# A change to a kernel

A Trainium2 kernel in raw Bass. Each change is traced through the code before it is run; then its result is given, and at the end why.

## The inputs

From the reference program:

~~~python
D_MODEL = 2048
BATCH = 1
SEQ = 512
DEPTH = 1
MEM_LEN = 256
HEAD_DIM = 128
N_CONV_GROUPS = 4
CONV_W = N_CONV_GROUPS * HEAD_DIM
CONV_K = 31
N_FOX_HEADS = 8
FOX_W = N_FOX_HEADS * HEAD_DIM
N_MEM_HEADS = 4
MEM_W = N_MEM_HEADS * HEAD_DIM
MIX_W = CONV_W + FOX_W + MEM_W
Q_BLOCK = 128
EPS = 1e-6
FORGET_BIAS_INIT = 2.0
SPLITS = (
    CONV_W,
    2 * CONV_W,
    3 * CONV_W,
    3 * CONV_W + FOX_W,
    3 * CONV_W + 2 * FOX_W,
    3 * CONV_W + 3 * FOX_W,
    3 * CONV_W + 3 * FOX_W + N_FOX_HEADS,
    3 * CONV_W + 4 * FOX_W + N_FOX_HEADS,
    3 * CONV_W + 4 * FOX_W + N_FOX_HEADS + MEM_W,
)
D_IN = 3 * CONV_W + 4 * FOX_W + N_FOX_HEADS + 2 * MEM_W
CHUNK = 64
MIX_WIDTH = D_MODEL
ATT_WIDTH = MIX_WIDTH // 2
HG_WIDTH = MIX_WIDTH - ATT_WIDTH
ATT_HEAD_DIM = 128
ATT_HEADS = ATT_WIDTH // ATT_HEAD_DIM
ATT_LEFT_CHUNKS = 8
ATT_BAND = ATT_LEFT_CHUNKS + 1
MAX_REL = 128
HG_EXPAND = 128
HG_HEADS = HG_WIDTH // HG_EXPAND
HG_KDIM = HG_EXPAND
def setup_inputs(seed=0):
    out = dict(first_inputs(seed))
    for name, value in second_inputs(seed + 1).items():
        if name != "x":
            out[name + "_2"] = value
    return out
def setup_inputs(seed=0):
    import zlib
    import numpy as np
    out = dict(_drawn_inputs(seed))
    spreads = {}
    factors = {'norm_g': 2.717,
     'mem_norm_g': 8.0,
     'b_f': 52.144,
     'conv_b': 7.751,
     'conv_ln_g': 5.496,
     'conv_ln_b': 8.0,
     'b_ada_2': 5.746,
     'q_norm_g_2': 8.0,
     'k_norm_g_2': 8.0,
     'rel_bias_2': 2.972,
     'lower_bounds_2': 2.842}
    for name, (base, spread) in spreads.items():
        noise = np.random.default_rng([zlib.crc32(name.encode()), seed]).standard_normal(out[name].shape)
        drawn = base * np.exp(spread * noise) if base else spread * noise
        out[name] = __import__('jax').numpy.asarray(drawn.astype(out[name].dtype))
    for name, factor in factors.items():
        out[name] = (out[name] * factor).astype(out[name].dtype)
    return out
~~~

## The kernel

This version passes the check below. Parts that the changes do not touch are left out, as marked.

~~~python
from contextlib import ExitStack
import concourse.bass as bass
from concourse import mybir
ALU = mybir.AluOpType
ACT = mybir.ActivationFunctionType
AX_X = mybir.AxisListType.X
F32 = mybir.dt.float32
F32R = mybir.dt.float32r
BF16 = mybir.dt.bfloat16
U16 = mybir.dt.uint16
P = 128
D = 2048
KT = D // P
S = 512
QT = S // P
MEM = 256
MT = MEM // P
# ... lines 18 to 29 left out
ADA_PIECE = D // 2
# ... lines 31 to 39 left out
PHASES = {
    "quad": (1, 4),
    "xnorm": (1, 0),
    "conv": (2, 2),
    "flog": (1, 1),
    "msum": (1, 0),
    "mem": (4, 2),
# ... lines 47 to 75 left out
        self.sem, self.base, self.per = sem, {}, {}
# ... lines 77 to 80 left out
    def at(self, phase, i, k):
        return self.per[phase] * i + (1 + self.base[phase] + k)
class Order:
    def __init__(self, eng, sem):
        self.eng, self.sem, self.n = eng, sem, 0
# ... lines 86 to 97 left out
def build(nc, wt, ada, bias, xT, memT, pw, cols_d, consts_d, starts_d, masks_d, spill, c_row, cum_rows, out):
    ctx = ExitStack()
    with ctx:
        def sb(name, shape, dt=F32, stack=ctx):
            return stack.enter_context(nc.sbuf_tensor(name, shape, dt))
        def sem(name):
            return ctx.enter_context(nc.semaphore(name))
        act_hi = sb("act_hi", [P, KT, S], F32R)
        act_lo = sb("act_lo", [P, KT, S], F32R)
        with ExitStack() as early:
            sb("early_pad", [P, 4, S], F32, early)
            mem_hi = sb("mem_hi", [P, KT, MEM], F32R, early)
        Y = sb("Y", [P, KT, S])
        raw = sb("raw", [P, 2, D])
        w_hi = sb("w_hi", [P, 2, D], F32R)
        w_lo = sb("w_lo", [P, 2, D], F32R)
# ... lines 114 to 129 left out
        wk = sb("wk", [P, 4, S])
# ... lines 131 to 136 left out
        mkv = sb("mkv", [P, 2, NMEMH, MEM])
        ada_ring = mkv[:, :, :, :].rearrange("p a h m -> p a (h m)")
        with ExitStack() as early:
            mem_raw = sb("mem_raw", [P, KT, MEM], F32, early)
        with ExitStack() as early:
            mem_lo = sb("mem_lo", [P, KT, MEM], F32R, early)
        mem_total, mem_norm = ssq_b[:, 0:MEM], ssq_b[:, MEM:2 * MEM]
# ... lines 144 to 148 left out
        c_all = sb("c_all", [P, D], F32, first)
# ... lines 150 to 154 left out
        tp2 = sb("tp2", [P, 2, 1280], F32, second)
        bt = sb("bt", [P, 2 * P + 1], F32, second)
        second.close()
        third = ExitStack()
        hqk = sb("hqk", [P, 2, S], F32, third)
        hq, hk, stage2 = hqk[:, 0, :], hqk[:, 1, :], hqk
        hb = sb("hb", [P, S], F32, third)
        heb = sb("heb", [P, S], F32, third)
        hqd = sb("hqd", [P, S], F32, third)
        hkd = sb("hkd", [P, S], F32, third)
        hz = sb("hz", [P, 2, S], F32, third)
        hd = sb("hd", [P, 2, S], F32, third)
        hvT = sb("hvT", [P, S], F32, third)
        hvn = sb("hvn", [P, QT, P], F32, third)
        hkn = sb("hkn", [P, QT, P], F32, third)
        hA = sb("hA", [P, QT, P], F32, third)
        hS = sb("hS", [P, NCH - 1, P], F32, third)
        starts = sb("starts", [P, S], F32, third)
        third.close()
        ps_p = ctx.enter_context(nc.psum_tensor("ps_p", [P, 2, S], F32))
        ps_s = ctx.enter_context(nc.psum_tensor("ps_s", [P, 2, S], F32))
        ps_t = ctx.enter_context(nc.psum_tensor("ps_t", [P, 2, S], F32))
        ps_o = ctx.enter_context(nc.psum_tensor("ps_o", [P, S], F32))
        ps_x = ctx.enter_context(nc.psum_tensor("ps_x", [P, S], F32))
# ... lines 179 to 184 stand in the diff
        first_split = sem("first_split")
        quad_done = sem("quad_done")
        s_x = [sem(f"s_x{n}") for n in range(4)]
        s_raw = [sem("s_raw0"), sem("s_raw1")]
        s_ada = [sem("s_ada0"), sem("s_ada1")]
        s_stage = [sem("s_stage0"), sem("s_stage1")]
        s_bias = sem("s_bias")
        s_pw = sem("s_pw")
        s_store = [sem("s_store0"), sem("s_store1")]
        w_hi_done = sem("w_hi_done")
        w_split = sem("w_split")
        proj_done = sem("proj_done")
        evac = [sem("evac0"), sem("evac1")]
        mem_split = sem("mem_split")
        moving = sem("moving")
        moving_hi = sem("moving_hi")
        conv_in = sem("conv_in")
        conv_out = sem("conv_out")
        ada_used = sem("ada_used")
        sqs = sem("sqs")
        mem_high = sem("mem_high")
        mem_sq = sem("mem_sq")
        mem_added = sem("mem_added")
        sq_x = sem("sq_x")
# ... lines 209 to 218 left out
        value_ready = Count(sem("value_ready"), mem=1, memh=1, fox=1, att=1, hg=1)
        heads_full = Count(sem("heads_full"), memh=1, fox=1, att=1, hg=1)
        heads_done = Count(sem("heads_done"), memh=1, fox=1, att=1, hg=1)
        gates = dict(quad=2, conv=1, flog=2, memh=1, fox=1, gate=4, att=1, hg=3)
        gate_in = Count(sem("gate_in"), quad=2, conv=1, flog=1, memh=1, fox=1, gate=4)
# ... lines 224 to 226 left out
        side_full = Count(sem("side_full"), xnorm=1, msum=1, mem=1, cums=1, fox=1, gate=2,
                     norm2=1, att=3, hg=3)
        side_free = Count(sem("side_free"), xnorm=1, msum=1, mem=1, cums=1, fox=1, gate=2,
# ... lines 230 to 267 left out
        credited = [w_hi_done, w_split, proj_done, *evac, moving, moving_hi] + [
            c.sem for c in (
                qk_ready, scores_full, scores_free, max_ready, exp_done, probs_ready, probsT_full,
                probsT_ready, value_ready, heads_full, heads_done, gate_in, gate_soft, gate_log, gate_sig,
                side_full, side_free, side_in, ln_ready, ln_soft, ln_log, ln_sig, pw_in, pw_full,
# ... lines 273 to 284 left out
        def tile_no(phase, i, j):
            return PHASES[phase][1] * i + (TILE0[phase] + j)
        def half(phase, i, j):
            return PHASES[phase][1] // 2 * i + (TILE0[phase] + j) // 2
        def slot(phase, j):
            return (TILE0[phase] + j) % 2
        def loop(eng, phase, body, peel=0, head=0, order=None):
            n = PHASES[phase][0]
            def once(i):
                if order is not None:
                    order.again()
                body(i)
                if order is not None:
                    order.settle()
            if order is not None:
                order.settle()
            for i in range(head):
                once(i)
            if n - peel - head > 1:
                with eng.Fori(head, n - peel) as i:
                    once(i)
            else:
                peel = n - head
            for i in range(n - peel, n):
                once(i)
# ... lines 310 to 327 stand in the diff
                    return
                sp.wait_ge(w_split, t + ahead)
                s = (TILE0[phase] + j + ahead) % 2
                sp.dma_start(raw[:, s, :], wt[t + ahead]).then_inc(s_raw[s], 16)
            load("quad", 0, 0, 2)
            for g in (2, 3):
                sp.dma_start(Y[:, 4 * g:4 * g + 4, :], xT[:, 4 * g:4 * g + 4, :]).then_inc(s_x[g], 16)
            load("quad", 0, 0)
            sp.dma_start(consts[:, :], consts_d).then_inc(s_const, 16)
            sp.dma_start(masks[:, :, :], masks_d).then_inc(s_const, 16)
            for n in range(4):
                sp.dma_start(mem_raw[:, 4 * n:4 * n + 4, :], memT[:, 4 * n:4 * n + 4, :]).then_inc(s_mem[n], 16)
            for j in range(1, 4):
                load("quad", 0, j)
            loop(sp, "conv", lambda i: [load("conv", i, j) for j in range(2)])
            load("flog", 0, 0)
            loop(sp, "mem", lambda i: [load("mem", i, j) for j in range(2)])
            loop(sp, "memh", lambda i: [load("memh", i, j) for j in range(2)])
            sp.wait_ge(value_ready.sem, value_ready.at("memh", 3, 1))
            sp.wait_ge(scores_full.sem, scores_full.at("memh", 3, 2))
            def ada_piece(g, slot):
                if isinstance(g, int) and g >= ADA_PIECES:
                    return
                if not isinstance(g, int) or g >= 2:
                    sp.wait_ge(ada_used, g - 1)
# ... lines 353 to 370 left out
            def out1(i):
                for j in range(2):
# ... lines 373 to 376 left out
                    if not (isinstance(i, int) and i == 7):
# ... lines 378 to 393 left out
            def out2(i):
                for j in range(2):
# ... lines 396 to 398 left out
                    if not (isinstance(i, int) and i == 7):
# ... lines 400 to 404 left out
        def _(pe):
            mm = pe.matmul
            def project(phase, i, j, hi=act_hi, lo=act_lo, n=S, order=range(KT), hooks=None, use=None):
                s = slot(phase, j)
                pe.wait_ge(w_split, tile_no(phase, i, j) + 2)
                pe.wait_ge(evac[s], half(phase, i, j) + 1)
                for at, k in enumerate(order):
                    if use == "y":
                        pe.wait_ge(moving, 1 + KT + at + 1)
                    elif use == "h":
                        pe.wait_ge(h_odd, at // 2 + 1) if at % 2 else pe.wait_ge(moving, 1 + 2 * KT + at // 2 + 1)
                    elif use == "y2":
                        pe.wait_ge(moving, 1 + 2 * KT + KT // 2 + at + 1)
                    wh, wl = w_hi[:, s, k * P:(k + 1) * P], w_lo[:, s, k * P:(k + 1) * P]
                    o = ps_p[:, s, 0:n]
                    mm(o, wh, hi[:, k, 0:n], start=at == 0, stop=False)
                    mm(o, wh, lo[:, k, 0:n], start=False, stop=False)
                    last = mm(o, wl, hi[:, k, 0:n], start=False, stop=at == KT - 1)
                    if at == KT - 1:
                        last.then_inc(proj_done, 1)
                    if hooks and at in hooks:
                        hooks[at]()
            def side(phase, i, k, body):
                pe.wait_ge(side_free.sem, side_free.at(phase, i, k))
                body().then_inc(side_full.sem, 1)
            def turn_value(phase, i, k, src, n):
                def body():
                    pe.wait_ge(value_ready.sem, value_ready.at(phase, i, 1))
                    for t in range(n):
# ... lines 434 to 439 stand in the diff
                pe.wait_ge(mem_added, KT)
                pe.wait_ge(mem_split, KT)
                return mm(ps_x[:, 0:MEM], ones, mem_total, start=True, stop=True)
            def x_sum():
                pe.wait_ge(s_const, 32)
                pe.wait_ge(side_in.sem, side_in.at("xnorm", 0, 2))
                mm(ps_x[:, :], ones, ssq_a[:, :], start=True, stop=False)
                return mm(ps_x[:, :], ones, r1[:, :], start=False, stop=True)
            def quad():
                banks = (ps_s[:, 0, :], ps_s[:, 1, :], ps_t[:, 0, :], ps_t[:, 1, :])
                for k in range(KT):
                    g, n = k // 4, k % 4
                    if g == 0:
                        pe.wait_ge(first_split, k + 1)
                    elif n == 0:
                        pe.wait_ge(w_split, TILE0["quad"] + g + 2)
                    pe.wait_ge(moving, 1 + k + 1)
                    if k == KT - 1:
                        side("xnorm", 0, 0, x_sum)
                    for m in range(4):
                        c = slice((n * 4 + m) * P, (n * 4 + m + 1) * P)
                        wh, wl = w_hi[:, g % 2, c], w_lo[:, g % 2, c]
                        mm(banks[m], wh, act_hi[:, k, :], start=k == 0, stop=False)
                        mm(banks[m], wh, act_lo[:, k, :], start=False, stop=False)
# ... lines 464 to 468 left out
            def mem(i):
                project("mem", i, 0, mem_hi, mem_lo, MEM)
                project("mem", i, 1, mem_hi, mem_lo, MEM, hooks={15: lambda: turn_value("mem", i, 0, wk[:, 3, :], MT)})
            def sum_rows(src, phase, i, k):
                def body():
                    pe.wait_ge(side_in.sem, side_in.at(phase, i, k + 1))
                    return mm(ps_x[:, :], ones, src, start=True, stop=True)
                return body
            quad()
            loop(pe, "conv", lambda i: [project("conv", i, j) for j in range(2)])
            project("flog", 0, 0, hooks={8: lambda: side("msum", 0, 0, mem_sum)})
            loop(pe, "mem", mem, head=1)
# ... lines 481 to 495 left out
            def weigh(phase, i, k, v, pt):
                pe.wait_ge(heads_done.sem, heads_done.at(phase, i, 0))
                pe.wait_ge(side_free.sem, side_free.at(phase, i, k))
# ... lines 499 to 503 left out
            def memh(i):
                def s2(b):
                    pe.wait_ge(qk_ready.sem, qk_ready.at("memh", i, 1))
                    pe.wait_ge(scores_free.sem, scores_free.at("memh", i, 0))
                    for t in (2 * b, 2 * b + 1):
                        last = mm(ps_s[:, b, (t % 2) * MEM:(t % 2 + 1) * MEM], qkv[:, 0, t * P:(t + 1) * P],
                                  mkv[:, 0, i, :], start=True, stop=True, skip_group_check=True)
                    last.then_inc(scores_full.sem, 1)
                def t2(j):
                    pe.wait_ge(probs_ready.sem, probs_ready.at("memh", i, 1))
                    pe.wait_ge(probsT_ready.sem, probsT_ready.at("memh", i, 0))
                    for t in range(QT):
                        last = pe.transpose(ps_t[:, j, t * P:(t + 1) * P],
                                            tp[:, 0, t * MEM + j * P:t * MEM + (j + 1) * P], ident)
# ... lines 518 to 529 left out
            def c_columns():
                pe.wait_ge(side_in.sem, side_in.at("cums", 0, 1))
                for t in range(QT):
                    pe.transpose(ps_x[:, t * NFOX:(t + 1) * NFOX], cT[0:NFOX, t * P:(t + 1) * P],
                                 ident[0:NFOX, 0:NFOX])
                for t in range(QT, 2 * QT):
                    last = pe.transpose(ps_x[:, t * NFOX:(t + 1) * NFOX], r1[0:NFOX, (t - QT) * P:(t - QT + 1) * P],
# ... lines 537 to 554 left out
            def channel_sum(k):
                def body():
                    pe.wait_ge(side_in.sem, side_in.at("gate", 0, k + 1))
                    for c in range(NCONV):
                        last = mm(ps_x[:, :], ones, (Y[:, c, :], qkv[:, c, :])[k], start=c == 0, stop=c == NCONV - 1)
# ... lines 560 to 574 left out
            def out1(i):
                first = isinstance(i, int) and i == 0
# ... lines 577 to 579 left out
            def both_sums():
                pe.wait_ge(squares_added.sem, squares_added.at("out1", 7, 1))
                mm(ps_o[:, :], ones, ssq_b[:, :], start=True, stop=False)
                mm(ps_x[:, :], ones, ssq_a[:, :], start=True, stop=False)
                pe.wait_ge(squares_ready.sem, squares_ready.at("out1", 7, 4))
                mm(ps_o[:, :], ones, wk[:, 3, :], start=False, stop=True)
                return mm(ps_x[:, :], ones, wk[:, 1, :], start=False, stop=True)
# ... lines 587 to 603 left out
            def hg(i):
# ... lines 605 to 621 left out
                def turn_keys():
                    pe.wait_ge(level_in.sem, level_in.at("hg", i, 1))
                    for t in range(QT):
                        last = pe.transpose(ps_x[:, t * P:(t + 1) * P], hkd[:, t * P:(t + 1) * P], ident)
                    return last
                def chunk_states():
                    pe.wait_ge(side_free.sem, side_free.at("hg", i, 2))
# ... lines 629 to 658 left out
        def _(act):
# ... lines 660 to 662 left out
            def split(phase, i, j, ahead=1):
                t = tile_no(phase, i, j) + ahead
                if isinstance(t, int) and t >= NTILES:
                    return
                s = (TILE0[phase] + j + ahead) % 2
                act.wait_ge(s_raw[s], 16 * (half(phase, i, j + ahead) + 1))
                act.wait_ge(proj_done, t if not isinstance(t, int) else max(t, 1))
                fn(w_hi[:, s, :], raw[:, s, :], ACT.Copy).then_inc(w_hi_done, 1)
            def rows(dst, src, width, tmp):
                o.step(fn(tmp, src, ACT.Ln, scale=1.0 / width, bias=eps_c))
                o.settle()
                return fn(dst, tmp, ACT.Exp, scale=-0.5)
            def softplus(dst, src, bias=None):
                if bias is None:
                    o.step(fn(dst, src, ACT.Abs))
                else:
                    o.step(fn(dst, src, ACT.Abs, bias=bias))
                o.settle()
                o.step(fn(dst, dst, ACT.Exp, scale=-1.0))
                o.settle()
                return fn(dst, dst, ACT.Ln, bias=one_c[0:dst.shape[0], :])
            def sigmoid(phase, i, j, k, src, dst):
                if src is None:
                    act.wait_ge(proj_done, tile_no(phase, i, j) + 2)
                    src = ps_p[:, slot(phase, j), :]
                else:
                    act.wait_ge(gate_in.sem, gate_in.at(phase, i, k))
# ... lines 690 to 695 stand in the diff
                    if g == 0:
                        act.wait_ge(s_first[k], 16)
                        c = slice(k * S, (k + 1) * S)
                        fn(w_hi[:, 0, c], raw[:, 0, c], ACT.Copy).then_inc(first_hi, 1)
                        act.wait_ge(s_early[k], 16)
                    elif k % 4 == 0:
                        act.wait_ge(s_x[g], 16)
                    fn(act_hi[:, k, :], Y[:, k, :], ACT.Identity, scale=col("norm_g", k)).then_inc(moving_hi, 1)
            def x_squares(g):
                for k in range(4 * g, 4 * g + 4):
                    if k >= 2:
                        act.wait_ge(sq_y if k % 2 else sq_x, k // 2)
                    fn(wk[:, k % 2, :], Y[:, k, :], ACT.Square).then_inc(sqs, 1)
            def mem_highs(g):
                act.wait_ge(s_mem[g], 16)
                for k in range(4 * g, 4 * g + 4):
                    fn(mem_hi[:, k, :], mem_raw[:, k, :], ACT.Identity, scale=col("mem_norm_g", k)).then_inc(mem_high, 1)
            x_hi(0)
            split("quad", 0, 0)
            x_hi(1)
            x_squares(0)
            x_hi(2)
            x_squares(1)
# ... lines 719 to 734 stand in the diff
            loop(act, "conv", conv, head=2, order=o)
# ... lines 736 to 745 stand in the diff
            act.dma_start(cum_rows, cT[0:NFOX, :]).then_inc(s_cum_rows, 16)
            act.wait_ge(c_ready, 1)
# ... lines 748 to 758 stand in the diff
            act.wait_ge(proj_done, tile_no("mem", 3, 1) + 2)
            act.wait_ge(s_cum_rows, 16)
            act.dma_start(Y[:, 4:4 + NFOX, :], cum_rows.unsqueeze(0).broadcast_to([P, NFOX, S])).then_inc(s_cum_all, 16)
            act.wait_ge(s_c_row, 16)
            act.dma_start(c_all[:, :], c_row.rearrange("p k -> (p k)").unsqueeze(0).broadcast_to([P, D])).then_inc(
                s_c_all, 16)
            def gate_exp(phase, i, j, k=1, dst=0, src=None):
                act.wait_ge(heads_done.sem, heads_done.at(phase, i, 0))
                sigmoid(phase, i, j, k, src, wk[:, dst, :])
            def memh(i):
                split("memh", i, 0)
                split("memh", i, 1)
                act.wait_ge(heads_full.sem, heads_full.at("memh", i, 0))
                fn(qkv[:, 3, 0:MEM], mkv[:, 1, i, :], ACT.Copy).then_inc(value_ready.sem, 1)
                act.wait_ge(max_ready.sem, max_ready.at("memh", i, 1))
                for t in range(QT):
                    e = fn(tp[:, 0, t * MEM:(t + 1) * MEM], ps_s[:, t // 2, t % 2 * MEM:(t % 2 + 1) * MEM], ACT.Exp,
                           bias=stat[:, 1, t:t + 1], accum_out=stat[:, 2, t:t + 1])
                    if t % 2:
                        e.then_inc(scores_free.sem, 1)
                    else:
                        o.step(e)
                fn(stat[:, 4, 0:1], one_c, ACT.Copy).then_inc(exp_done.sem, 1)
                for j in range(MT):
# ... lines 783 to 788 left out
            act.wait_ge(side_full.sem, side_full.at("cums", 0, 1))
            o.step(fn(r1c[:, :], ps_x[:, QT * NFOX:2 * QT * NFOX].rearrange("p (t h) -> p t h", h=NFOX)[:, :, 0], ACT.Copy))
            o.settle()
            fn(cn[:, :, :].rearrange("p t h -> p (t h)"), ps_x[:, 0:QT * NFOX], ACT.Copy).then_inc(side_free.sem, 1)
# ... lines 793 to 802 left out
            def value_out(phase, i, j, dst):
# ... lines 804 to 806 left out
                act.sem_inc(evac[slot(phase, j)], 1)
                act.sem_inc(value_ready.sem, 1)
            def value_turned(phase, i, k, dst):
                act.wait_ge(side_full.sem, side_full.at(phase, i, k))
                fn(dst, ps_x[:, :], ACT.Copy).then_inc(side_free.sem, 1)
# ... lines 812 to 826 left out
            def conv_gate(j):
                sigmoid("gate", 0, j, j + 1, wk[:, 1, :], wk[:, 2, :])
# ... lines 829 to 838 left out
            act.wait_ge(side_full.sem, side_full.at("gate", 0, 2))
            rows(wk[:, 0, :], ps_x[:, :], NCONV * P, ssq_b[:, :]).then_inc(side_free.sem, 1)
# ... lines 841 to 873 left out
            def out1(i):
                if not (isinstance(i, int) and i == 0):
# ... lines 876 to 883 left out
            act.wait_ge(side_full.sem, side_full.at("norm2", 0, 1))
            rows(r1[:, :], ps_x[:, :], D, wk[:, 2, :]).then_inc(norm2_rows.sem, 1)
            act.wait_ge(norm2_mean.sem, norm2_mean.at("norm2", 0, 1))
            rows(wk[:, 2, :], wk[:, 3, :], D, wk[:, 2, :]).then_inc(norm2_rows.sem, 1)
# ... lines 888 to 896 left out
            def att(i):
# ... lines 898 to 902 left out
                def norm_rows(j):
                    act.wait_ge(side_full.sem, side_full.at("att", i, j + 1))
                    o.step(fn(wk[:, 1, :], ps_x[:, :], ACT.Ln, scale=1.0 / P, bias=eps_c))
                    o.settle()
                    act.sem_inc(side_free.sem, 1)
# ... lines 908 to 925 left out
            def hg(i):
# ... lines 927 to 949 left out
                sigmoid("hg", i, 1, 2, None, wk[:, 3, :])
                split("hg", i, 2)
                act.wait_ge(side_full.sem, side_full.at("hg", i, 1))
                fn(hkn[:, :, :].rearrange("p t d -> p (t d)"), ps_x[:, :], ACT.Copy).then_inc(side_free.sem, 1)
# ... lines 954 to 960 left out
                sigmoid("hg", i, 3, 3, None, wk[:, 2, :])
                act.wait_ge(side_full.sem, side_full.at("hg", i, 3))
                o.step(fn(ssq_a[:, :], ps_x[:, :], ACT.Ln, scale=1.0 / P, bias=eps_c))
                o.settle()
                act.sem_inc(side_free.sem, 1)
# ... lines 966 to 969 left out
                if k == KT - 1:
                    act.wait_ge(heads_done.sem, heads_done.at("hg", 7, 1))
                elif k == 0:
                    act.wait_ge(heads_done.sem, heads_done.at("hg", 7, 0))
                fn(act_hi[:, k, :], Y[:, k, :], ACT.Copy).then_inc(moving_hi, 1)
            def out2(i):
                split("out2", i, 0)
                split("out2", i, 1)
            loop(act, "out2", out2, peel=1)
        @block.vector
        def _(dve):
            o = Order(dve, own["dve"])
            tt, ts, stt = dve.tensor_tensor, dve.tensor_scalar, dve.scalar_tensor_tensor
            def do(ins):
                o.step(ins)
                o.settle()
            def split(phase, i, j, ahead=1):
                t = tile_no(phase, i, j) + ahead
                if isinstance(t, int) and t >= NTILES:
                    return
                s = (TILE0[phase] + j + ahead) % 2
                dve.wait_ge(w_hi_done, t + 2)
                tt(w_lo[:, s, :], raw[:, s, :], w_hi[:, s, :].bitcast(F32), ALU.subtract).then_inc(w_split, 1)
            def log_sigmoid(phase, i, j, k, dst):
# ... lines 994 to 999 stand in the diff
                    if g == 0:
                        dve.wait_ge(first_hi, k + 1)
                        c = slice(k * S, (k + 1) * S)
                        last = tt(w_lo[:, 0, c], raw[:, 0, c], w_hi[:, 0, c].bitcast(F32), ALU.subtract)
                        last.then_inc(first_split, 1)
                    dve.wait_ge(moving_hi, 1 + k + 1)
                    stt(act_lo[:, k, :], Y[:, k, :], col("norm_g", k), act_hi[:, k, :].bitcast(F32), ALU.mult,
                        ALU.subtract).then_inc(moving, 1)
                if g == 0:
                    dve.wait_ge(first_split, 4)
                    dve.sem_inc(w_split, 1)
                    dve.sem_inc(w_hi_done, 1)
            def x_sums(g):
                for k in range(4 * g + 1, 4 * g + 4, 2):
                    dve.wait_ge(sqs, k + 1)
                    if k == 1:
                        ins = dve.tensor_copy(r1[:, :], wk[:, 1, :])
                    else:
                        dve.wait_ge(sq_y, k // 2)
                        ins = tt(r1[:, :], r1[:, :], wk[:, 1, :], ALU.add)
                    ins.then_inc(sq_y if k < KT - 1 else side_in.sem, 1)
            def gate_z(phase, i, k, bank, z):
                o.step(tt(z, bank, r1[:, :], ALU.mult))
                o.settle()
                dve.sem_inc(gate_in.sem, 1)
            def log_sigmoid_z(phase, i, k, z, dst):
                dve.wait_ge(gate_soft.sem, gate_soft.at(phase, i, k))
                stt(dst, z, 0.0, dst, ALU.min, ALU.subtract).then_inc(gate_log.sem, 1)
                dve.wait_ge(gate_sig.sem, gate_sig.at(phase, i, k))
            def mem_lows(g):
                for k in range(4 * g, 4 * g + 4):
                    dve.wait_ge(mem_high, k + 1)
                    dve.wait_ge(mem_sq, k + 1)
                    stt(mem_lo[:, k, :], mem_raw[:, k, :], col("mem_norm_g", k), mem_hi[:, k, :].bitcast(F32), ALU.mult,
                        ALU.subtract).then_inc(mem_split, 1)
            x_lo(0)
            split("quad", 0, 0)
            x_lo(1)
            x_sums(0)
            x_lo(2)
            x_sums(1)
# ... lines 1041 to 1048 stand in the diff
            l0, l1 = col("lower_bounds_2", 0, 8), col("lower_bounds_2", 8, 8)
            do(tt(hcol[:, 0, :], l0, l1, ALU.max))
            do(tt(hcol[:, 3, :], l0, hcol[:, 0, :], ALU.subtract))
            tt(hcol[:, 4, :], l1, hcol[:, 0, :], ALU.subtract).then_inc(conv_in, 1)
            banks = (ps_s[:, 0, :], ps_s[:, 1, :], ps_t[:, 0, :], ps_t[:, 1, :])
            dve.wait_ge(side_free.sem, side_free.at("xnorm", 0, 1))
            for n in range(2):
                dve.wait_ge(quad_done, 2 * n + 1)
                gate_z("quad", 0, n + 1, banks[2 * n], wk[:, 1, :])
                dve.wait_ge(proj_done, 5) if n else dve.wait_ge(quad_done, 2)
                do(tt(upad[:, n, TAPS - 1:TAPS - 1 + S], banks[2 * n + 1], r1[:, :], ALU.mult))
# ... lines 1060 to 1068 stand in the diff
                dve.sem_inc(evac[s0], 1)
                log_sigmoid_z("conv", i, 1, wk[:, 1, :], wk[:, 0, :])
                do(tt(wk[:, 0, :], wk[:, 0, :], r1[:, :], ALU.mult))
                split("conv", i, 1)
                mem_lows(2 * i + 1)
                dve.wait_ge(proj_done, tile_no("conv", i, 1) + 2)
                tt(upad[:, 2 + i, TAPS - 1:TAPS - 1 + S], ps_p[:, s1, :], wk[:, 0, :], ALU.mult).then_inc(evac[s1], 1)
            loop(dve, "conv", conv, head=2, order=o)
            o.settle()
            o.again()
            dve.wait_ge(evac[slot("conv", 1)], half("conv", 1, 1) + 2)
            def conv_tap(tap):
                w0 = COLS["conv_w"][0]
                o.settle()
                for c in range(NCONV):
                    o.step(stt(Y[:, c, :], upad[:, c, bass.ds(tap, S)], cols[:, bass.ds(tap + (w0 + c * TAPS), 1)],
                               Y[:, c, :], ALU.mult, ALU.add))
            split("flog", 0, 0)
            for c in range(NCONV):
                o.step(ts(Y[:, c, :], upad[:, c, 0:S], col("conv_w", c * TAPS), col("conv_b", c), ALU.mult, ALU.add))
            for tap in range(1, TAPS0):
                conv_tap(tap)
            s = slot("flog", 0)
            dve.wait_ge(proj_done, tile_no("flog", 0, 0) + 2)
# ... lines 1093 to 1098 stand in the diff
            dve.wait_ge(gate_soft.sem, gate_soft.at("flog", 0, 1))
            dve.sem_inc(gate_log.sem, 1)
            do(tt(wk[0:NFOX, 2, :], wk[0:NFOX, 2, :], wk[0:NFOX, 1, :], ALU.subtract))
            do(dve.memset(wk[0:NFOX, 3, :], 1.0))
            dve.tensor_tensor_scan(cT[0:NFOX, :], wk[0:NFOX, 3, :], wk[0:NFOX, 2, :], 0.0, ALU.mult,
                                   ALU.add).then_inc(side_in.sem, 1)
            dve.wait_ge(gate_soft.sem, gate_soft.at("flog", 0, 2))
# ... lines 1106 to 1113 stand in the diff
                    dve.wait_ge(side_free.sem, side_free.at("msum", 0, 1))
                dve.wait_ge(side_full.sem, side_full.at("mem", i, 0))
# ... lines 1116 to 1122 stand in the diff
                dve.sem_inc(evac[s1], 1)
            loop(dve, "mem", mem, head=1, order=o)
            o.settle()
            o.again()
            def silu_z(phase, i, j, e, k=1):
                z = wk[:, 1, :]
                dve.wait_ge(proj_done, tile_no(phase, i, j) + 2)
                gate_z(phase, i, k, ps_p[:, slot(phase, j), :], z)
                dve.sem_inc(evac[slot(phase, j)], 1)
                log_sigmoid_z(phase, i, k, z, e)
                do(tt(wk[:, 3, :], z, e, ALU.mult))
            def silu_gate(phase, i, j, e, k=1):
                log_sigmoid(phase, i, j, k, e)
                do(tt(wk[:, 3, :], ps_p[:, slot(phase, j), :], e, ALU.mult))
                dve.sem_inc(evac[slot(phase, j)], 1)
            def memh(i):
                split("memh", i, 0)
                for n in range(TAPS_MEM):
                    conv_tap(TAPS_MEM * i + (TAPS0 + n))
                o.settle()
                dve.wait_ge(proj_done, tile_no("memh", i, 0) + 2)
                dve.wait_ge(heads_full.sem, heads_full.at("memh", i, 0))
                do(stt(qkv[:, 0, :], ps_p[:, slot("memh", 0), :], SCALE, r1[:, :], ALU.mult, ALU.mult))
                dve.sem_inc(evac[slot("memh", 0)], 1)
                dve.sem_inc(qk_ready.sem, 1)
# ... lines 1148 to 1155 left out
                for t in range(QT):
                    e = tp[:, 0, t * MEM:(t + 1) * MEM]
# ... lines 1158 to 1186 left out
            dve.wait_ge(side_free.sem, side_free.at("cums", 0, 1))
# ... lines 1188 to 1207 left out
            def fox(i):
# ... lines 1209 to 1213 left out
                dve.sem_inc(evac[slot("fox", 0)], 1)
# ... lines 1215 to 1220 left out
                dve.sem_inc(evac[slot("fox", 1)], 1)
# ... lines 1222 to 1240 left out
            def conv_gate(j):
                dve.wait_ge(proj_done, tile_no("gate", 0, j) + 2)
                gate_z("gate", 0, j + 1, ps_p[:, slot("gate", j), :], wk[:, 1, :])
                dve.sem_inc(evac[slot("gate", j)], 1)
# ... lines 1245 to 1248 left out
            dve.wait_ge(side_full.sem, side_full.at("gate", 0, 1))
            do(ts(ssq_b[:, :], ps_x[:, :], 1.0 / (NCONV * P), None, ALU.mult))
            dve.sem_inc(side_free.sem, 1)
# ... lines 1252 to 1257 left out
            dve.wait_ge(side_free.sem, side_free.at("gate", 0, 2))
# ... lines 1259 to 1303 left out
            def out1(i):
                for j in range(2):
                    s = slot("out1", j)
                    if not (isinstance(i, int) and i + j == 0):
# ... lines 1308 to 1313 left out
                    dve.sem_inc(evac[s], 1)
# ... lines 1315 to 1321 left out
            dve.sem_inc(side_free.sem, 1)
# ... lines 1323 to 1338 left out
            def att(i):
                def normed(j, gcol):
# ... lines 1341 to 1343 left out
                    dve.sem_inc(evac[s], 1)
# ... lines 1345 to 1376 left out
            def hg(i):
# ... lines 1378 to 1383 left out
                dve.sem_inc(evac[s], 1)
# ... lines 1385 to 1404 left out
                dve.sem_inc(evac[s], 1)
# ... lines 1406 to 1440 left out
                tt(Y[:, 8 + i, :], wk[:, 2, :], wk[:, 3, :], ALU.mult).then_inc(heads_done.sem, 1)
                dve.wait_ge(heads_done.sem, heads_done.at("hg", i, 1))
            loop(dve, "hg", hg, order=o)
            o.settle()
            o.again()
            for k in range(KT):
                dve.wait_ge(moving_hi, 1 + 2 * KT + KT // 2 + k + 1)
                tt(act_lo[:, k, :], Y[:, k, :], act_hi[:, k, :].bitcast(F32), ALU.subtract).then_inc(moving, 1)
            def out2(i):
                for j in range(2):
                    s = slot("out2", j)
                    split("out2", i, j)
                    dve.wait_ge(s_stage[j], 16 * 8 + 16 * i + 16)
                    dve.wait_ge(s_store[j], 16 * 8 + 16 * i)
                    do(stt(wk[:, j, :], stage2[:, j, :], cols[:, bass.ds(2 * i + (COLS["final_g"][0] + j), 1)], r1[:, :],
                           ALU.mult, ALU.mult))
                    dve.wait_ge(proj_done, tile_no("out2", i, j) + 2)
                    o.step(stt(wk[:, j, :], ps_p[:, s, :], mod[:, bass.ds(2 * i + (2 * KT + j), 1)], wk[:, j, :],
                               ALU.mult, ALU.add))
                    o.settle()
                    dve.sem_inc(evac[s], 1)
                    dve.sem_inc(s_out, 1)
            loop(dve, "out2", out2, peel=1, order=o)
        @block.gpsimd
# ... lines 1465 to 1470 stand in the diff
                if k == 0:
                    ins = pool.tensor_copy(ssq_a[:, :], wk[:, 0, :])
                else:
                    pool.wait_ge(sq_x, k // 2)
                    ins = tt(ssq_a[:, :], ssq_a[:, :], wk[:, 0, :], ALU.add)
                ins.then_inc(sq_x if k < KT - 2 else side_in.sem, 1)
            for k in range(KT):
                if k % 4 == 0:
                    pool.wait_ge(s_mem[k // 4], 16)
                m = mem_raw[:, k, :]
                if k == 0:
                    o.step(tt(mem_total, m, m, ALU.mult))
                    o.settle()
                    pool.sem_inc(mem_sq, 1)
                    pool.sem_inc(mem_added, 1)
                else:
                    o.step(tt(mem_norm, m, m, ALU.mult))
                    o.settle()
                    pool.sem_inc(mem_sq, 1)
                    o.step(tt(mem_total, mem_total, mem_norm, ALU.add))
                    o.settle()
                    pool.sem_inc(mem_added, 1)
            def out1(i):
                for j in range(1 if isinstance(i, int) and i == 7 else 2):
# ... lines 1495 to 1504 left out
            def hg(i):
                for n in range(NLEV):
                    pool.wait_ge(level_exps.sem, level_exps.at("hg", i, n + 1))
                    if n == 0:
                        pool.wait_ge(side_full.sem, side_full.at("hg", i, 0))
# ... lines 1510 to 1528 left out
def _tiles(np, w, starts):
    out = np.zeros((len(starts), P, KT, P), np.float32)
    for n, s in enumerate(starts):
        c = w[:, s:min(s + P, w.shape[1])] if not isinstance(s, tuple) else w[:, s[0]:s[1]]
        out[n, :, :, :c.shape[1]] = c.reshape(KT, P, c.shape[1]).transpose(1, 0, 2)
    return out.reshape(len(starts), P, D)
def kernel(**inputs):
# ... lines 1536 to 1542 left out
    CW, FW = NCONV * P, NFOX * P
# ... lines 1544 to 1555 left out
    quad = np.stack([w1[:, c:c + P].reshape(4, 4, P, P).transpose(0, 2, 1, 3) for c in (CW, 0, CW + P, P)], axis=3)
    quad = quad.reshape(4, P, D)
    wt = np.concatenate([
        quad, _tiles(np, w1, first[:5]), _tiles(np, wkv, [t for h in range(NMEMH) for t in (mv + h * P, h * P)]),
# ... lines 1560 to 1604 left out
    arrays = {
# ... lines 1606 to 1609 left out
        "memT": a["mem"][0].T.reshape(KT, P, MEM).transpose(1, 0, 2),
# ... lines 1611 to 1624 left out
    return np.ascontiguousarray(np.asarray(got).reshape(D, S).T)[None]
~~~

## The check

Each version is built for the chip and then run in the instruction-level simulator with its race detector on. The run must end, and the outputs must be finite and agree with the reference within bounds. A version can fail by a data race, a semaphore race, a deadlock, NaN or inf, wrong values, a read of memory that it has not written, or a refusal by the build. The simulator fills memory that was never written with NaN and refuses most reads of bytes that still belong to an earlier tile.

## Change 1, to the kernel above

~~~diff
--- before.py
+++ after.py
@@ -179,6 +179,7 @@
         s_const = sem("s_const")
         s_cols = sem("s_cols")
         s_mem = [sem(f"s_mem{n}") for n in range(4)]
+        s_credits = sem("s_credits")
         s_first = [sem(f"s_first{n}") for n in range(4)]
         s_early = [sem(f"s_early{n}") for n in range(4)]
         first_hi = sem("first_hi")
@@ -310,18 +311,14 @@
         block = ctx.enter_context(nc.Block())
         @block.sync
         def _(sp):
-            for c in credited:
-                sp.sem_inc(c, 1)
             sp.dma_start(cols[:, :], cols_d).then_inc(s_cols, 16)
-            for n in range(2):
-                sp.sem_inc(evac[n], 2)
-            sp.sem_inc(s_raw[0], 16)
             for k in range(4):
                 c = slice(k * S, (k + 1) * S)
                 sp.dma_start(raw[:, 0, c], wt[0][:, c]).then_inc(s_first[k], 16)
                 sp.dma_start(Y[:, k, :], xT[:, k, :]).then_inc(s_early[k], 16)
             sp.dma_start(raw[:, 1, :], wt[1]).then_inc(s_raw[1], 16)
             sp.dma_start(Y[:, 4:8, :], xT[:, 4:8, :]).then_inc(s_x[1], 16)
+            sp.wait_ge(s_credits, 1)
             def load(phase, i, j, ahead=3):
                 t = tile_no(phase, i, j)
                 if isinstance(t, int) and t + ahead >= NTILES:
@@ -434,6 +431,7 @@
                         last = pe.transpose(ps_x[:, t * P:(t + 1) * P], src[:, t * P:(t + 1) * P], ident)
                     return last
                 side(phase, i, k, body)
+            pe.wait_ge(s_credits, 1)
             pe.wait_ge(s_cols, 16)
             def mem_sum():
                 pe.wait_ge(s_const, 32)
@@ -690,6 +688,7 @@
                 softplus(dst, src).then_inc(gate_soft.sem, 1)
                 act.wait_ge(gate_log.sem, gate_log.at(phase, i, k))
                 fn(dst, dst, ACT.Exp).then_inc(gate_sig.sem, 1)
+            act.wait_ge(s_credits, 1)
             act.wait_ge(s_cols, 16)
             def x_hi(g):
                 for k in range(4 * g, 4 * g + 4):
@@ -719,16 +718,19 @@
             split("quad", 0, 1)
             x_hi(3)
             x_squares(2)
+            split("quad", 0, 2)
             x_squares(3)
-            split("quad", 0, 2)
             split("quad", 0, 3)
+            mem_highs(0)
             act.wait_ge(side_full.sem, side_full.at("xnorm", 0, 1))
             rows(r1[:, :], ps_x[:, :], D, wk[:, 3, :]).then_inc(side_free.sem, 1)
-            for n in range(2):
-                sigmoid("quad", 0, n, n + 1, wk[:, 1, :], wk[:, 0, :])
-                mem_highs(n)
+            sigmoid("quad", 0, 0, 1, wk[:, 1, :], wk[:, 0, :])
+            split("conv", 0, 0)
+            sigmoid("quad", 0, 1, 2, wk[:, 1, :], wk[:, 0, :])
+            mem_highs(1)
             def conv(i):
-                split("conv", i, 0)
+                if i:
+                    split("conv", i, 0)
                 sigmoid("conv", i, 0, 1, wk[:, 1, :], wk[:, 0, :])
                 split("conv", i, 1)
                 mem_highs(2 + i)
@@ -736,10 +738,14 @@
             o.settle()
             o.again()
             split("flog", 0, 0)
+            split("mem", 0, 0)
             act.wait_ge(gate_in.sem, gate_in.at("flog", 0, 1))
             softplus(wk[0:NFOX, 1, :], wk[0:NFOX, 0, :]).then_inc(gate_soft.sem, 1)
             act.sem_inc(gate_sig.sem, 1)
             softplus(c_act[:, :], col("c_2", 0, KT)).then_inc(gate_soft.sem, 1)
+            split("mem", 0, 1)
+            act.wait_ge(side_full.sem, side_full.at("msum", 0, 1))
+            rows(mem_norm, ps_x[:, 0:MEM], D, mem_total).then_inc(side_free.sem, 1)
             act.wait_ge(gate_log.sem, gate_log.at("flog", 0, 2))
             fn(c_act[:, :], c_act[:, :], ACT.Exp).then_inc(gate_sig.sem, 1)
             act.wait_ge(side_in.sem, side_in.at("cums", 0, 1))
@@ -748,11 +754,10 @@
             act.dma_start(c_row, c_act[:, :]).then_inc(s_c_row, 16)
             act.wait_ge(conv_in, 1)
             fn(hcol[:, 3:5, :], hcol[:, 3:5, :], ACT.Exp).then_inc(lb_exp, 1)
-            act.wait_ge(side_full.sem, side_full.at("msum", 0, 1))
-            rows(mem_norm, ps_x[:, 0:MEM], D, mem_total).then_inc(side_free.sem, 1)
             def mem(i):
-                split("mem", i, 0)
-                split("mem", i, 1)
+                if not isinstance(i, int):
+                    split("mem", i, 0)
+                    split("mem", i, 1)
                 act.wait_ge(side_full.sem, side_full.at("mem", i, 1))
                 fn(mkv[:, 1, i, :], ps_x[:, 0:MEM], ACT.Copy).then_inc(side_free.sem, 1)
             loop(act, "mem", mem, head=1)
@@ -994,6 +999,7 @@
                 dve.wait_ge(gate_soft.sem, gate_soft.at(phase, i, k))
                 stt(dst, ps_p[:, slot(phase, j), :], 0.0, dst, ALU.min, ALU.subtract).then_inc(gate_log.sem, 1)
                 dve.wait_ge(gate_sig.sem, gate_sig.at(phase, i, k))
+            dve.wait_ge(s_credits, 1)
             dve.wait_ge(s_cols, 16)
             def x_lo(g):
                 for k in range(4 * g, 4 * g + 4):
@@ -1041,8 +1047,8 @@
             split("quad", 0, 1)
             x_lo(3)
             x_sums(2)
+            split("quad", 0, 2)
             x_sums(3)
-            split("quad", 0, 2)
             split("quad", 0, 3)
             do(dve.memset(upad[:, :, 0:TAPS - 1], 0.0))
             dve.wait_ge(s_const, 32)
@@ -1060,9 +1066,12 @@
                 log_sigmoid_z("quad", 0, n + 1, wk[:, 1, :], wk[:, 0, :])
                 u = upad[:, n, TAPS - 1:TAPS - 1 + S]
                 do(tt(u, u, wk[:, 0, :], ALU.mult))
+                if n == 0:
+                    split("conv", 0, 0)
             def conv(i):
                 s0, s1 = slot("conv", 0), slot("conv", 1)
-                split("conv", i, 0)
+                if i:
+                    split("conv", i, 0)
                 mem_lows(2 * i)
                 dve.wait_ge(proj_done, tile_no("conv", i, 0) + 2)
                 gate_z("conv", i, 1, ps_p[:, s0, :], wk[:, 1, :])
@@ -1093,6 +1102,7 @@
             z8, b_f = wk[0:NFOX, 0, :], cols[0:NFOX, COLS["b_f"][0]:COLS["b_f"][0] + 1]
             do(tt(z8, ps_p[0:NFOX, s, :], r1[0:NFOX, :], ALU.mult))
             dve.sem_inc(evac[s], 1)
+            split("mem", 0, 0)
             do(ts(z8, z8, b_f, None, ALU.add))
             dve.sem_inc(gate_in.sem, 1)
             do(ts(wk[0:NFOX, 2, :], z8, 0.0, None, ALU.min))
@@ -1106,8 +1116,10 @@
             stt(c_act[:, :], col("c_2", 0, KT), 0.0, c_act[:, :], ALU.min, ALU.subtract).then_inc(gate_log.sem, 1)
             dve.wait_ge(gate_sig.sem, gate_sig.at("flog", 0, 2))
             tt(c_act[:, :], c_act[:, :], col("c_2", 0, KT), ALU.mult).then_inc(c_ready, 1)
+            split("mem", 0, 1)
             def mem(i):
-                split("mem", i, 0)
+                if not isinstance(i, int):
+                    split("mem", i, 0)
                 s0, s1 = slot("mem", 0), slot("mem", 1)
                 dve.wait_ge(proj_done, tile_no("mem", i, 0) + 2)
                 if isinstance(i, int) and i == 0:
@@ -1116,7 +1128,8 @@
                 do(tt(wk[:, 3, 0:MEM], ps_p[:, s0, 0:MEM], mem_norm, ALU.mult))
                 dve.sem_inc(evac[s0], 1)
                 dve.sem_inc(value_ready.sem, 1)
-                split("mem", i, 1)
+                if not isinstance(i, int):
+                    split("mem", i, 1)
                 dve.wait_ge(proj_done, tile_no("mem", i, 1) + 2)
                 o.step(tt(mkv[:, 0, i, :], ps_p[:, s1, 0:MEM], mem_norm, ALU.mult))
                 o.settle()
@@ -1465,6 +1478,12 @@
         def _(pool):
             o = Order(pool, own["pool"])
             tt = pool.tensor_tensor
+            for c in credited:
+                pool.sem_inc(c, 1)
+            for n in range(2):
+                pool.sem_inc(evac[n], 2)
+            pool.sem_inc(s_raw[0], 16)
+            pool.sem_inc(s_credits, 1)
             pool.wait_ge(s_cols, 16)
             for k in range(0, KT, 2):
                 pool.wait_ge(sqs, k + 1)
~~~

### Trace

**Step 1. Hunks.**
- New semaphore `s_credits`.
- SP: the increments of `credited`, `evac` and `s_raw[0]` leave. `wait_ge(s_credits, 1)` follows the first ten DMAs and the two after them.
- PE, ACT, DVE: the same wait before `s_cols`.
- ACT: quad tile 3's split moves before `x_squares(3)`; `mem_highs(0)` moves before the xnorm rows; `split("conv", 0, 0)` sits between the quad sigmoids; `split("mem", 0, 0)`, `split("mem", 0, 1)` and the `mem_norm` rows move into the flog stretch; guards go into `conv` and `mem`.
- DVE: matching split moves and guards.
- Pool: the credits, then `sem_inc(s_credits, 1)`.

**Step 2. Who can touch a credited semaphore early?**
Before its wait SP increments only `s_cols`, `s_first`, `s_early`, `s_raw[1]` and `s_x[1]`. The printed part of `credited` names none of them; three lines of that list are left out. `s_raw[0]` first gets a DMA increment from `load("quad", 0, 0, 2)`, after SP's wait. PE, ACT and DVE wait before any use. Pool credits in its own stream, then waits. Could `s_credits` reach 1 before the credits land? All are increments issued one after another by Pool's sequencer, with no engine work among them, and `s_credits` is the last. The start values are unchanged: `evac` 3 each, `s_raw[0]` 16, the others 1. One more semaphore is small beside the 256 on the core, of which some are reserved; the total is not printed.

**Step 3. Quad splits.**
From the constants, quad tiles are 0-3, conv 4-7, flog 8, mem 9-16. `split("quad", 0, 2)` handles tile 3, slot 1. ACT waits `s_raw[1]` >= 32 (tiles 1 and 3) and `proj_done` >= 3, which is the credit plus groups 0 and 1. The group increment is in left-out lines, but the unchanged waits use the same counts.

Does moving it ahead of `x_squares(3)` form a cycle? Group 1 needs `moving` up to k=7, and `x_lo(1)` comes earlier on DVE. The square sums are needed only at k=15. DVE waits `w_hi_done` >= 5: credit, its own increment, tiles 1, 2, 3. ACT makes that before `x_squares(3)`, whose k=15 waits `sq_y` >= 7 from DVE's k=13 sum; DVE gets there after its split. No cycle.

**Step 4. `mem_highs(0)` over Y.**
`early_pad` takes 8192 bytes and `mem_hi` the next 16384. Both are freed before Y is placed, so `mem_hi` overlays Y[4..11], and elements 0-3 cover Y[4] and Y[5]. Can DVE still be reading those? `x_lo(1)` reads them. ACT's preceding `split("quad", 0, 3)` waits `proj_done` >= 4, so group 2 is finished. PE waited `moving` >= 13 for k=11, so DVE had finished reading through Y[11]. ACT's own squares of Y[4] and Y[5] precede it, and `x_squares(3)` had already waited on sums behind them. The source `mem_raw` is covered by `wait_ge(s_mem[g], 16)`. SP issues that DMA after `w_split` >= 3, with no dependence on the moved work. The order of writing groups 0, 1, 2, 3 is kept, so `mem_high` counts still match `mem_lows`.

**Step 5. Conv tile 5.**
`split("conv", 0, 0)`: slot 1, `s_raw[1]` >= 48 (tiles 1, 3, 5), `proj_done` >= 5 (the whole quad). SP loads tile 5 once `w_split` >= 5, when tile 3 is split. DVE arrives after quad gate 0 and waits `w_hi_done` >= 7. ACT reaches the split after its first sigmoid, which DVE has already answered with `gate_log`. ACT's second sigmoid waits `gate_in` from DVE's n=1, after the DVE split. The order agrees on both engines. wk[:, 0] and wk[:, 1] are untouched by the split.

The guard `if i:` is met by Python ints: n=2, head=2 leaves no `Fori` and an empty tail. Trip 0 skips; trip 1 splits tile 7. For `mem_lows`, trip 0 needs groups 0 and 1, both written before ACT's conv. Trip 1 needs 2 and 3, written in ACT trips 0 and 1. The last comes after ACT's `split("conv", 1, 1)`, which DVE also passes first.

**Step 6. Tile 10.**
ACT's `split("mem", 0, 0)`: slot 0, `s_raw[0]` >= 96, which is the credit plus tiles 2, 4, 6, 8, 10. The load of tile 10 waits `w_split` >= 10, tile 8's split. `proj_done` >= 10 means flog has been projected. Does flog need ACT beyond this point? PE waits `evac[0]` >= 5 (3 plus tiles 4 and 6). Its hook waits `mem_added` and `mem_split` at 16 and `side_free` after xnorm, all earlier. DVE splits tile 10 after flog's `evac` and before `gate_in`, waiting `w_hi_done` >= 12; ACT has provided that before it waits on `gate_in`. This closes without a cycle.

**Step 7. Tile 11.**
Slot 1, `s_raw[1]` >= 96 (tiles 1, 3, 5, 7, 9, 11); SP loads tile 11 at `w_split` >= 11, tile 9's split. `proj_done` >= 11 requires mem tile 9. PE needs `w_split` >= 11 and `evac[1]` >= 5 (3 plus tiles 5 and 7), and no ACT result. DVE's split comes after `c_ready` and waits `w_hi_done` >= 13. ACT does its split before waiting for flog's second `gate_log`, so DVE's wait can be met. PE's tile 10 needs `w_split` >= 12 and `evac[0]` >= 6, both given.

**Step 8. `mem_norm` rows moved.**
They write mem_total as scratch, then mem_norm. Is the pool or PE still using either? PE waited `mem_added` >= KT before its matmul, and ACT waits that matmul's `side_full`. Scratch and source are free. The intermediate `o.step` and `o.settle` remain. `side_free` is raised before DVE's `wait_ge(side_free.sem, side_free.at("msum", 0, 1))`, which still stands before the read of mem_norm. PE's next ps_x writer is mem's value turn, waiting on that release. `c_act` is not touched by the rows, and its DVE handshakes keep their counts.

**Step 9. The mem loop.**
Head trip i=0 skips both splits; tiles 10 and 11 are already made. `Fori(1, 4)` passes a non-int, so trip 1 makes tiles 12 and 13, and trip 3 makes 16 and 17, as before. ACT and DVE skip alike, so no tile is missed or doubled. SP's load for tile 12 waits `w_split` >= 12, after raw slot 0 holding tile 10 has been read. The third split of slot 0 thus reads the right tile.

**Step 10. Weighing.**
Arithmetic is unchanged, and no operand or allocation changes shape. The riskiest new access is `mem_highs(0)` writing over Y[4:6]; the `proj_done` >= 4 wait in the preceding split closes it against DVE's reads through PE's `moving` waits, and the sums that `x_squares(3)` waited on close it against ACT's squares. The early tile 10 and 11 splits were the deadlock candidates, and both are fed by work upstream. The remaining doubt lies in left-out lines and in how the race detector treats the Pool credits. The forecast is a pass.

Verdict before the run: it passes the check (chance of passing: 90 in 100).

### Result

The version passed the check.

## Why change 1 passed

A near version failed with a semaphore race:

~~~text
SemaphoreRace: Activation (I-3062) increments semaphore 138:moving_hi from 2 to 3 and is not ordered after DVE (I-4038)'s wait for it >= 2, which can be met by SP (I-69) (incremented it to 2) and also by this update: on hardware the wait may pass after either.
~~~

From that version to this one:

~~~diff
--- before.py
+++ after.py
@@ -180,4 +180,5 @@
         s_cols = sem("s_cols")
         s_mem = [sem(f"s_mem{n}") for n in range(4)]
+        s_credits = sem("s_credits")
         s_first = [sem(f"s_first{n}") for n in range(4)]
         s_early = [sem(f"s_early{n}") for n in range(4)]
@@ -318,9 +319,5 @@
             sp.dma_start(raw[:, 1, :], wt[1]).then_inc(s_raw[1], 16)
             sp.dma_start(Y[:, 4:8, :], xT[:, 4:8, :]).then_inc(s_x[1], 16)
-            for c in credited:
-                sp.sem_inc(c, 1)
-            for n in range(2):
-                sp.sem_inc(evac[n], 2)
-            sp.sem_inc(s_raw[0], 16)
+            sp.wait_ge(s_credits, 1)
             def load(phase, i, j, ahead=3):
                 t = tile_no(phase, i, j)
@@ -435,4 +432,5 @@
                     return last
                 side(phase, i, k, body)
+            pe.wait_ge(s_credits, 1)
             pe.wait_ge(s_cols, 16)
             def mem_sum():
@@ -691,4 +689,5 @@
                 act.wait_ge(gate_log.sem, gate_log.at(phase, i, k))
                 fn(dst, dst, ACT.Exp).then_inc(gate_sig.sem, 1)
+            act.wait_ge(s_credits, 1)
             act.wait_ge(s_cols, 16)
             def x_hi(g):
@@ -1001,4 +1000,5 @@
                 stt(dst, ps_p[:, slot(phase, j), :], 0.0, dst, ALU.min, ALU.subtract).then_inc(gate_log.sem, 1)
                 dve.wait_ge(gate_sig.sem, gate_sig.at(phase, i, k))
+            dve.wait_ge(s_credits, 1)
             dve.wait_ge(s_cols, 16)
             def x_lo(g):
@@ -1479,4 +1479,10 @@
             o = Order(pool, own["pool"])
             tt = pool.tensor_tensor
+            for c in credited:
+                pool.sem_inc(c, 1)
+            for n in range(2):
+                pool.sem_inc(evac[n], 2)
+            pool.sem_inc(s_raw[0], 16)
+            pool.sem_inc(s_credits, 1)
             pool.wait_ge(s_cols, 16)
             for k in range(0, KT, 2):
~~~

Moving the credits is the place most likely to break. The kernel before the change put `sp.sem_inc(c, 1)` ahead of the `cols` DMA on SP, and the `act.wait_ge(s_cols, 16)` and `dve.wait_ge(s_cols, 16)` lines ordered these credits before any use. The near version issued the credits after its first DMAs, so `s_cols` no longer covered them.

Its message shows the result. DVE's first wait on `moving_hi` in `x_lo`, for >= 2, means one credit plus ACT's k=0. SP's increment made the value 2, so ACT had likely already added one. ACT's next increment, to 3, could also have met that wait.

This version gives the credits on Pool and ends them with `pool.sem_inc(s_credits, 1)`. SP, ACT and DVE each wait for 1 first. Every credit then precedes ACT's first increment, and >= 2 again means credit plus k=0. The rule behind the message: an increment that a wait did not count must be ordered after that wait or after the increments that the wait counted.

The early `mem_highs(0)` writes over `Y[4]` and `Y[5]`. `proj_done` >= 4 in `split("quad", 0, 3)` covers DVE's reads of them, because the projection of k=11 had waited for `moving` >= 13; ACT's own squares of them are covered by the sums that `x_squares(3)` had waited on. The early splits of tiles 10 and 11 wait only on work that comes earlier.

On a chip. No chip run of this version is shown, and a pass in the simulator leaves that open.

The trace in hindsight. The forecast was right. Step 2 decided it: the credits all precede `s_credits`, and its users wait before touching them. Step 4 closed the overlay and steps 6 and 7 the early splits; their counts hold on recounting.

Step 1 is false in "the first ten DMAs and the two after them": there are nine (one `cols`, eight in the loop), then two, eleven in all. Step 9 is false in "The third split of slot 0": tile 12 is the seventh tile in slot 0, after 0, 2, 4, 6, 8 and 10.

The pass settles, for the simulator, the doubt about how the race detector treats Pool's credits. Step 2 on the `credited` list and step 3 on the group increment of `proj_done` rested partly on left-out lines.

To carry over. When starting credits of counting semaphores move to another place or engine, check that each increment that a wait did not count is ordered after that wait or after the increments it counted, for instance because every engine that increments them first waits for something issued after the last credit; a wait that covered them before, such as `s_cols`, may no longer do so.
